# A change to a kernel

A Trainium2 kernel in raw Bass. Each change is traced through the code before it is run; then its result is given, and at the end why.

## The inputs

From the reference program:

~~~python
D_MODEL = 1024
BATCH = 1
SEQ = 512
DEPTH = 2
GRID_W = 64
CTX_LEN = 256
HEAD_DIM = 64
ATT_HEADS = (D_MODEL // 2) // HEAD_DIM
ATT_KV_HEADS = ATT_HEADS // 4
ATT_GROUP = ATT_HEADS // ATT_KV_HEADS
ATT_WIDTH = ATT_HEADS * HEAD_DIM
KV_WIDTH = ATT_KV_HEADS * HEAD_DIM
WINDOW = 128
BLOCK = 128
ROPE_BASE = 10000.0
RWKV_HEADS = (D_MODEL // 2) // HEAD_DIM
RWKV_WIDTH = RWKV_HEADS * HEAD_DIM
DECAY_LORA = 64
ICLR_LORA = 64
GATE_LORA = 128
MLP_HIDDEN = 4 * D_MODEL
N_EVEN = (DEPTH + 1) // 2
N_ODD = DEPTH // 2
NORM_EPS = 1e-6
GN_EPS = 64e-5
ATT_SPLITS = (ATT_WIDTH, KV_WIDTH, KV_WIDTH)
RWKV_SPLITS = (RWKV_WIDTH, RWKV_WIDTH, RWKV_WIDTH, DECAY_LORA, DECAY_LORA, ICLR_LORA, ICLR_LORA, GATE_LORA)
ATT_IN_WIDTH = ATT_WIDTH + 2 * KV_WIDTH
RWKV_IN_WIDTH = 3 * RWKV_WIDTH + 2 * DECAY_LORA + 2 * ICLR_LORA + GATE_LORA
AB_IN_WIDTH = ATT_IN_WIDTH + RWKV_IN_WIDTH
MIX_WIDTH = ATT_WIDTH + RWKV_WIDTH
F32 = jnp.float32
_drawn_inputs = setup_inputs
def setup_inputs(seed: int = 0) -> dict:
    key = jax.random.key(seed)
    ks = jax.random.split(key, 26)
    D = D_MODEL
    def nrm(k, shape, s):
        return jax.random.normal(k, shape, F32) * s
    return {
        'x': nrm(ks[0], (BATCH, SEQ, D), 1.0),
        'c': nrm(ks[1], (BATCH, D), 1.0),
        'ctx': nrm(ks[2], (BATCH, CTX_LEN, D), 1.0),
        'c_ctx': nrm(ks[3], (D,), 1.0),
        'mod_w': nrm(ks[4], (DEPTH, D, 6 * D), 0.5 * D ** -0.5),
        'mod_b': nrm(ks[5], (DEPTH, 6 * D), 0.02),
        'norm_g': 1.0 + nrm(ks[6], (DEPTH, 4, D), 0.02),
        'mlp_w1': nrm(ks[7], (DEPTH, D, MLP_HIDDEN), D ** -0.5),
        'mlp_w2': nrm(ks[8], (DEPTH, MLP_HIDDEN, D), MLP_HIDDEN ** -0.5),
        'ab_w_in': nrm(ks[9], (N_EVEN, D, AB_IN_WIDTH), D ** -0.5),
        'ab_w_out': nrm(ks[10], (N_EVEN, MIX_WIDTH, D), MIX_WIDTH ** -0.5),
        'att_sink': nrm(ks[11], (N_EVEN, ATT_HEADS), 0.5),
        'rwkv_mu': jax.random.uniform(ks[12], (N_EVEN, RWKV_IN_WIDTH), F32, 0.0, 1.0),
        'rwkv_w0': nrm(ks[13], (N_EVEN, 2, RWKV_WIDTH), 0.5),
        'rwkv_w2': nrm(ks[14], (N_EVEN, 2, DECAY_LORA, RWKV_WIDTH), 0.5 * DECAY_LORA ** -0.5),
        'rwkv_a0': nrm(ks[15], (N_EVEN, 2, RWKV_WIDTH), 0.5),
        'rwkv_a2': nrm(ks[16], (N_EVEN, 2, ICLR_LORA, RWKV_WIDTH), 0.5 * ICLR_LORA ** -0.5),
        'rwkv_g2': nrm(ks[17], (N_EVEN, GATE_LORA, RWKV_WIDTH), GATE_LORA ** -0.5),
        'rwkv_kk': 0.85 + nrm(ks[18], (N_EVEN, RWKV_WIDTH), 0.05),
        'rwkv_ka': 1.0 + nrm(ks[19], (N_EVEN, RWKV_WIDTH), 0.05),
        'rwkv_rk': nrm(ks[20], (N_EVEN, RWKV_HEADS, HEAD_DIM), 0.1),
        'rwkv_ln_w': 1.0 + nrm(ks[21], (N_EVEN, RWKV_WIDTH), 0.02),
        'rwkv_ln_b': nrm(ks[22], (N_EVEN, RWKV_WIDTH), 0.02),
        'conv_w_in': nrm(ks[23], (N_ODD, D, 3 * D), D ** -0.5),
        'conv_w': nrm(ks[24], (N_ODD, 3, D), 3.0 ** -0.5),
        'conv_w_out': nrm(ks[25], (N_ODD, D, D), D ** -0.5),
    }
def setup_inputs(seed=0):
    import zlib
    import numpy as np
    out = dict(_drawn_inputs(seed))
    spreads = {}
    factors = {'norm_g': 2.715,
     'att_sink': 64.0,
     'rwkv_w2': 2.894,
     'rwkv_kk': 61.21,
     'rwkv_ka': 2.758,
     'rwkv_ln_w': 38.814,
     'rwkv_ln_b': 34.924}
    for name, (base, spread) in spreads.items():
        noise = np.random.default_rng([zlib.crc32(name.encode()), seed]).standard_normal(out[name].shape)
        drawn = base * np.exp(spread * noise) if base else spread * noise
        out[name] = __import__('jax').numpy.asarray(drawn.astype(out[name].dtype))
    for name, factor in factors.items():
        out[name] = (out[name] * factor).astype(out[name].dtype)
    return out
~~~

## The kernel

This version passes the check below. Parts that the changes do not touch are left out, as marked.

~~~python
_PRM = [("modb0", 48), ("modb1", 48), ("g00", 8), ("g01", 8), ("g02", 8), ("g03", 8), ("g10", 8), ("g11", 8),
        ("g12", 8), ("g13", 8), ("mu", 15), ("w0", 8), ("a0", 8), ("kk", 4), ("ka", 4), ("rk", 4), ("lnw", 4),
        ("lnb", 4), ("cw", 24), ("sink", 8), ("c", 16)]
_CST = [("ident", 128), ("ones", 128), ("onesh", 128), ("scan", 768), ("nupper", 64), ("upper_eq", 64), ("nlvl1", 64),
        ("eye64", 64), ("lvl", 5 * 64), ("fold", 2)]
_CSA = [("rot", 128), ("cos", 512), ("sin", 512), ("band_lo", 128), ("band_hi", 128)]
def _columns(table):
    at, out = 0, {}
    for name, n in table:
        out[name] = (at, n)
        at += n
    return out, at
# ... lines 13 to 34 left out
def build(nc, A):
# ... lines 36 to 40 left out
    MUL, ADD, SUB, MAX, MIN = ALU.mult, ALU.add, ALU.subtract, ALU.max, ALU.min
    P = 128
    T = A["x"].shape[2]
    C = A["ctx"].shape[2]
    KT = A["x"].shape[1]
    N = C + T
    D = KT * P
    EPS, GN_EPS = 1e-6, 64e-5
    DECAY = 0.6065306597126334
    HD = 64
    PAIRS = 4
    Q = 64
    G = 2 * N // P
    GD = N // P
    GC = C // P
    NBLK = A["w"].shape[0]
    S_IN, S_MOD, S_OUT, S_MLP0, S_CIN, S_COUT, S_MLP1 = 0, 11, 35, 39, 71, 83, 87
# ... lines 58 to 61 left out
    csa_at, NCSA = _columns(_CSA)
# ... lines 63 to 67 left out
    def sb(stack, name, shape, dt=F32):
        return stack.enter_context(nc.sbuf_tensor(own(name), shape, dt))
    until_rwkv, until_mlp = ExitStack(), ExitStack()
    signals = {until_rwkv: [], until_mlp: [], top: []}
    def sems(stack, *names):
        out = [stack.enter_context(nc.semaphore(own(n))) for n in names]
        signals[stack] += out
        return out
# ... lines 76 to 78 left out
    class Chain:
        def __init__(self, eng, sem):
            self.eng, self.sem, self.n = eng, sem, 0
        def __call__(self, ins):
            self.n += 1
            ins.then_inc(self.sem, 1)
            self.eng.wait_ge(self.sem, self.n)
# ... lines 86 to 89 left out
    raw = [sb(top, f"raw{s}", [P, KT, 256]) for s in range(2)]
# ... lines 91 to 96 left out
    def bank(i, lo=0, hi=512):
        return psum[i // 2][:, (i % 2) * 512 + lo:(i % 2) * 512 + hi]
    def K(name, lo=0, hi=None):
        a, n = cst_at[name]
        return cst[:, a + lo:a + (n if hi is None else hi)]
# ... lines 102 to 104 left out
    def R(name, lo=0, hi=None):
        a, n = prm_at[name]
        return prm[:, a + lo:a + (n if hi is None else hi)]
    raw_loaded = sems(top, "raw_loaded0", "raw_loaded1")
    hi_ready = sems(top, "hi_ready0", "hi_ready1")
    split_ready = sems(top, "split_ready0", "split_ready1")
    mod_used = sems(top, "mod_used0", "mod_used1")
    tile_done = [sems(top, f"tile_done{s}0", f"tile_done{s}1") for s in range(2)]
    tile_free = [sems(top, f"tile_free{s}0", f"tile_free{s}1") for s in range(2)]
    def is_mod(n):
        return S_MOD <= n < S_OUT
    def nth(n):
        return sum(is_mod(m) == is_mod(n) for m in range(n % 2, n + 1, 2))
    def keep_warm(n, out, width=512):
        for _ in range(n):
            nc.tensor.matmul(out[:, 0:width], K("ones"), cst[:, 0:width], start=True, stop=True)
    TG = T // P
# ... lines 122 to 130 left out
    def sp_load(sp, n, up=0):
        sp.dma_start(raw[n % 2][:].rearrange("p k m -> p (k m)"), A["w"][n + up]).then_inc(raw_loaded[n % 2], 16)
    def sp_next(sp, n, up=0):
# ... lines 134 to 169 left out
    qT, rT = yb[:, 0:PAIRS, :], yb[:, PAIRS:KT, :]
    attT = qT
    kk2 = sb(mix, "kk2", [P, 2, PAIRS, N])
    kT, kkT = kk2[:, 0], kk2[:, 1]
    mixed_in = sb(mix, "mixed_in", [P, (PAIRS + 2) * N + T])
    vT = mixed_in[:, 0:PAIRS * N].rearrange("p (a n) -> p a n", n=N)
    lora = mixed_in[:, PAIRS * N:(PAIRS + 2) * N].rearrange("p (a n) -> p a n", n=N)
    gT = mixed_in[:, (PAIRS + 2) * N:]
    lw = sb(mix, "lw", [P, PAIRS, 2, P])
    att_in = ExitStack()
    att_buf = sb(att_in, "att_buf", [P, NCSA + 2 * N])
# ... lines 181 to 198 left out
        S = sems(until_rwkv, "const_in", "x_in", "cst_in", "csig", "cs_ready", "eps_ready", "early_used", "rows_ready", "folded",
                 "mod_ready", "sq_ready", "sq_used", "acc_ready", "ssum_done", "total_ready", "root_ready", "inv_ready",
                 "rst_done", "hf_ready", "hs_ready", "hhi_ready", "h_even", "h_odd", "dve_chain")
# ... lines 202 to 210 left out
            def _(sp):
                sp.dma_start(prm[:], A["prm"]).then_inc(const_in, 16)
                for n in range(EARLY - 1):
                    sp.dma_start(early[n], A["wm0"][n]).then_inc(early_in[n], 16)
                sp.wait_ge(early_used, 1)
                sp_load(sp, S_IN)
                sp.wait_ge(early_used, 2)
                sp.dma_start(early[EARLY - 1], A["wm0"][EARLY - 1]).then_inc(early_in[EARLY - 1], 16)
                sp.wait_ge(early_used, EARLY)
                sp_load(sp, S_IN + 1)
                sp_next(sp, S_IN)
# ... lines 222 to 349 left out
            def _(pool):
                pool_lo(pool, S_IN, W)
                for k in range(1, KT, 2):
                    pool.wait_ge(hhi_ready, k + 1)
                    nc.gpsimd.tensor_tensor(hT[1][:, k], hf[k % 4], hT[0][:, k].bitcast(F32), SUB)\
                        .then_inc(h_odd, 1)
                pool_lo(pool, S_IN + 1, W)
    xs = x[:].rearrange("p k t -> p (k t)")
# ... lines 358 to 363 stand in the diff
        nb = sb(st, "nb", [P, N + 2])
# ... lines 365 to 372 stand in the diff
            + [(vT[:, i, :], 0) for i in range(4)] + [(lora[:, i, :], 0) for i in range(2)] + [(gT[:], C)]
        mixed_tiles = [4, 5, 6, 7] + list(range(10, 21))
        NB = S_MOD - S_IN
# ... lines 376 to 379 left out
        with nc.Block() as block:
            @block.sync
            def _(sp):
# ... lines 383 to 389 stand in the diff
                sp.wait_ge(roped, PAIRS + 1)
                sp.wait_ge(tile_free[0][0], nth(S_IN + 4))
                for lo, hi in ((0, HD), (HD, P)):
                    sp.dma_start(key_swap[lo:hi], key_rot[P - hi:P - lo]).then_inc(swap_in, 16)
                sp.wait_ge(swap_in, 32)
                sp.wait_ge(later_in, 16 * PAIRS)
            @block.tensor
            def _(pe):
                def in_turn(n, tiles, spans):
                    s = n % 2
                    pe.wait_ge(split_ready[s], nth(n))
                    for m in range(tiles):
                        pe.wait_ge(tile_free[(n - 1) % 2][m], nth(n - 1))
                        for k in range(KT):
                            for w, e in ((0, 0), (0, 1), (1, 0)):
                                for lo, hi in spans:
# ... lines 406 to 412 stand in the diff
                    for g in range(GD):
# ... lines 414 to 417 left out
                    last.then_inc(kspread, 1)
                for n in range(S_IN + 1, S_MOD):
# ... lines 420 to 442 left out
                    if n == SUM_AT:
                        for p in range(PAIRS):
                            pe.wait_ge(ksq_ready, p + 1)
                            for g in range(GD):
                                at = 2 * (p * GD + g)
# ... lines 448 to 456 left out
            def _(pool):
                with pool.Fori(0, (NB - 3) // 2) as turn:
                    up = 2 * turn
                    for j in range(2):
                        pool_lo(pool, S_IN + 2 + j, W, up)
# ... lines 462 to 467 stand in the diff
                        nc.scalar.activation(kinv[:].rearrange("p g h -> p (g h)"), ksum, ACT.Sqrt).then_inc(kroot_ready, 1)
                    for m in range(2):
                        t = 2 * (n - S_IN) + m
# ... lines 471 to 476 stand in the diff
                        if t not in mixed_tiles:
# ... lines 478 to 480 left out
                        else:
# ... lines 482 to 490 left out
                            for lo, hi in segs:
                                i = nc.scalar.activation(d[:, lo - first:hi - first], acc(n, m, lo, hi), ACT.Copy,
                                                         scale=mus[:, 0, j:j + 1])
# ... lines 494 to 505 left out
            def _(dve):
# ... lines 507 to 518 left out
                for j in range(15):
# ... lines 520 to 535 left out
                    if m or j == 14:
# ... lines 537 to 543 left out
                        if n == SUM_AT:
# ... lines 545 to 547 left out
                            nc.vector.reciprocal(flat, flat).then_inc(kinv_ready, 1)
                        if n in INV_AT:
                            for p in range(2 * INV_AT.index(n), 2 * INV_AT.index(n) + 2):
                                dve.wait_ge(kspread, p + 1)
                                nc.vector.scalar_tensor_tensor(kkT[:, p, :], kT[:, p, :], R("kk", p, p + 1),
# ... lines 553 to 562 stand in the diff
        s_done, banded, max_ready, exp_ready, pt_done, pt_ready, o_done, o_ready, ot_done, dve_chain = S
        units = [(i, b, h) for i in range(PAIRS) for b in range(NQ) for h in range(2)]
        NU = len(units)
        def keys(b):
            return [j for j in (b - 1, b, b + 1) if 0 <= j < NQ]
        def width(u):
            return (2 + len(keys(units[u][1]))) * P
        def transposed_at(u, c):
            return bank(4 + u % 2, c * P, (c + 1) * P) if c < 4 else bank(6 + u % 2, 0, P)
# ... lines 572 to 579 stand in the diff
                    act.wait_ge(max_ready, u + 1)
                    if u >= 2:
# ... lines 582 to 584 left out
                    nc.scalar.activation(pr[u % 2][:, 0:width(u)], psum[u % 2][:, 0:width(u)], ACT.Exp,
                                         bias=nmx[:, e:e + 1], scale=HD ** -0.5,
                                         accum_out=rs[:, e:e + 1]).then_inc(exp_ready, 1)
                    nc.scalar.activation(es[:, e:e + 1], R("sink", 2 * i + h, 2 * i + h + 1), ACT.Exp,
                                         bias=nmx[:, e:e + 1], scale=1.0).then_inc(exp_ready, 1)
# ... lines 590 to 599 left out
                for u in range(NU + 1):
                    if u < NU:
# ... lines 602 to 608 stand in the diff
                def scores(u):
                    i, b, h = units[u]
# ... lines 611 to 616 left out
                    at = C + js[0] * P
# ... lines 618 to 663 left out
            def _(dve):
                link = Chain(dve, dve_chain)
                bands = [0]
                def maximum(u):
# ... lines 668 to 676 left out
                            bands[0] += 1
                    dve.wait_ge(banded, bands[0])
# ... lines 679 to 684 stand in the diff
                    link(nc.vector.tensor_tensor(den[:, e:e + 1], rs[:, e:e + 1], es[:, e:e + 1], ADD))
                    link(nc.vector.reciprocal(den[:, e:e + 1], den[:, e:e + 1]))
                def output(u):
                    i, b, h = units[u]
                    e = u % 4
                    dve.wait_ge(o_done, u + 1)
                    nc.vector.tensor_scalar(oS[:, i, b, h * HD:(h + 1) * HD], out_at(u), den[:, e:e + 1], None,
# ... lines 692 to 757 stand in the diff
        kind = ORDER[i][0] in BY_ACT
        before = sum((k in BY_ACT) == kind for k, _ in ORDER[:i + 1])
        return (b_act, NACT * p + before) if kind else (b_dve, NDVE * p + before)
    def ring(i, b, lo=0, hi=384):
# ... lines 762 to 769 stand in the diff
    with nc.Block() as block:
        @block.sync
        def _(sp):
            for n in range(S_MOD, S_OUT):
# ... lines 774 to 780 stand in the diff
                r = raw[n % 2]
                b = n - S_MOD
                pool.wait_ge(raw_loaded[n % 2], 16 * (n // 2 + 1))
                nc.gpsimd.tensor_tensor(r[:], r[:], cs[:, :, 0].unsqueeze(2).to_broadcast([P, KT, 256]), MUL)\
                    .then_inc(mprod_ready, 1)
# ... lines 786 to 790 left out
            def key_products(p):
# ... lines 792 to 796 left out
                i.then_inc(kpk_ready, 1)
                for d in range(2):
                    for k, lo, hi in in_order(d, kkT[:, p, :]):
                        i = nc.gpsimd.tensor_tensor(BT[:, d, lo:hi], BT[:, d, lo:hi], k, MUL)
# ... lines 801 to 807 stand in the diff
                for t in range(TURNS):
                    modulation(S_MOD + TURNS * p + t, t)
        @block.tensor
        def _(pe):
            def lora_piece(p, i):
# ... lines 813 to 821 stand in the diff
                    last = nc.tensor.transpose(ring(i, g // 3, (g % 3) * P, (g % 3 + 1) * P),
                                               src[:, g * P:(g + 1) * P], K("ident"))
                return last
            def products(i, d, kind):
                for g in range(GC if kind in ("RB", "RK") else 0, GD):
                    for c in range(2):
                        for h in range(2):
# ... lines 829 to 833 left out
                            at = (g - (GC if kind in ("RB", "RK") else 0)) * Q
# ... lines 835 to 980 left out
            def results(p):
# ... lines 982 to 1027 left out
                for d in (1, 0):
# ... lines 1029 to 1032 left out
                    for g in range(GD):
                        for c in range(2):
                            for h in range(2):
                                o = bank((6 if d == 0 else 0) + c, g * Q, (g + 1) * Q)[half(h)]
                                r = slice(h * Q, (h + 1) * Q)
                                nc.tensor.matmul(o, btt[half(c), d, g, r], EF[half(c), d, g, h, 1, :], start=True,
                                                 stop=False)
# ... lines 1040 to 1047 stand in the diff
                results(p)
            pe.wait_ge(g_ready, 2 * PAIRS)
            for s in range(1, STEPS + 1):
                for d in range(2):
                    if s > 1:
                        pe.wait_ge(z_ready, 2 * STEPS * (PAIRS - 1) + 2 * (s - 2) + d + 1)
# ... lines 1054 to 1058 left out
                    last.then_inc(c_done, 1)
# ... lines 1060 to 1062 left out
        def _(act):
            def gate(p, i):
# ... lines 1065 to 1074 stand in the diff
                nc.scalar.activation(Pp[:, d, :, 1:Q + 1], AT_[:, d, :].rearrange("p (n j) -> p n j", j=Q), ACT.Exp,
# ... lines 1076 to 1083 stand in the diff
            def reversed_values(p):
                act.wait_ge(prod_ready, 2 * p + 2)
                nc.scalar.activation(Pn[:, 0, 0:C], vT[:, p, 0:C][:, ::-1], ACT.Copy)
                nc.scalar.activation(Pn[:, 0, C:N], vT[:, p, C:N][:, ::-1], ACT.Copy).then_inc(vr_ready, 1)
# ... lines 1088 to 1128 left out
            def results(p):
                for k in range(3):
# ... lines 1131 to 1134 left out
                    i.then_inc(ef_ready, 1)
                act.wait_ge(y0_done, p + 1)
                own = psum[2][:, :].rearrange("p (c d g j) -> p d c g j", c=2, d=2, j=Q)
# ... lines 1138 to 1149 stand in the diff
                results(p)
        @block.vector
        def _(dve):
            link = Chain(dve, dve_chain)
            def wide(name, dims, lo=0, hi=None):
                m = K(name, lo, hi).unsqueeze(1).unsqueeze(1)
                return m.to_broadcast([P, *dims, Q])
            def cumulate(p, d):
                dve.wait_ge(sig_ready, NP * p + 4)
                nc.vector.tensor_tensor_scan(AT_[:, d, :], K("scan"), AT_[:, d, :], 0.0, MUL, ADD).then_inc(cum_ready, 1)
            def key_sums(p):
                dve.wait_ge(kpk_ready, p + 1)
                link(nc.vector.tensor_tensor(bs[:], KTL[:, 0, C:N], KTL[:, 1, C:N][:, ::-1], ADD))
                nc.vector.scalar_tensor_tensor(bs[:], bs[:], R("rk", p, p + 1), rT[:, p, :], MUL, MUL).then_inc(bs_ready, 1)
            def scaled_keys(p):
                dve.wait_ge(exp_ready, 4 * p + 4)
                dve.wait_ge(bs_ready, p + 1)
                nc.vector.tensor_tensor(KTL[:], KTL[:], Pn[:], MUL).then_inc(prod_ready, 1)
                dve.wait_ge(bb_ready, p + 1)
                nc.vector.tensor_tensor(BT[:], BT[:], Pn[:], MUL).then_inc(prod_ready, 1)
            def decayed(p):
                dve.wait_ge(exp_ready, 4 * p + 4)
                nc.vector.tensor_copy(PC[:, p % 3, :], Pp[:].rearrange("p d n j -> p (d n) j")[:, :, Q])
                nc.vector.tensor_tensor(AT_[:, 0, :].rearrange("p (n j) -> p n j", j=Q),
                                        kkT[:, p, :].rearrange("p (n j) -> p n j", j=Q), Pp[:, 0, :, 0:Q], MUL)
                for k, lo, hi in in_order(1, kkT[:, p, :]):
                    o = AT_[:, 1, lo:hi].rearrange("p (g c j) -> p g c j", c=2, j=Q)[:, :, ::-1, :]
                    i = nc.vector.tensor_tensor(o, k.rearrange("p (g c j) -> p g c j", c=2, j=Q),
                                                Pp[:, 1, lo // Q:hi // Q, 0:Q].rearrange("p (g c) j -> p g c j", c=2), MUL)
                i.then_inc(at_ready, 1)
            def receptance(p):
                r = rT[:, p, :]
                for d in range(2):
                    i = nc.vector.tensor_tensor(RT[:, d, :].rearrange("p (n j) -> p n j", j=Q),
                                                (r[:, ::-1] if d else r).rearrange("p (n j) -> p n j", j=Q),
                                                Pp[:, d, C // Q:NCH, 1:Q + 1], MUL)
                i.then_inc(rt_ready, 1)
# ... lines 1187 to 1254 left out
            def features(p):
                key_sums(p)
                scaled_keys(p)
                decayed(p)
            def results(p):
# ... lines 1260 to 1282 left out
                nc.vector.tensor_tensor(o, own[:, 1], o, ADD).then_inc(y0_ready, 1)
                for d in (1, 0):
                    dve.wait_ge(g_done, 2 * p + 2 - d)
                    pc = PC[:, p % 3, NCH * d:NCH * d + NCH].rearrange("p (g c) -> p c g", c=2)
# ... lines 1287 to 1298 stand in the diff
                results(p)
            for s in range(1, STEPS + 1):
                for d in range(2):
                    dve.wait_ge(c_done, STEPS * (PAIRS - 1) + 2 * (s - 1) + d + 1)
                    nc.vector.scalar_tensor_tensor(Z[:, d, s - 1, :], bank(6 + d, (s % 2) * Q, (s % 2 + 1) * Q),
                                                   PC[:, (PAIRS - 1) % 3, NCH * d + s:NCH * d + s + 1],
                                                   GP[:, d, s * Q:(s + 1) * Q], MUL, ADD).then_inc(z_ready, 1)
# ... lines 1306 to 1311 stand in the diff
    h = [sb(out_proj, f"ho{i}", [P, KT, T], F32R) for i in range(2)]
    with ExitStack() as st:
# ... lines 1314 to 1316 left out
        S = sems(top, "mean_done", "yc_ready", "gsq_ready", "gsum_done", "root_ready", "ginv_ready", "gate_done", "gated",
# ... lines 1318 to 1324 left out
            def _(sp):
                for j in range(2):
                    sp_next(sp, S_OUT + j)
                sp.wait_ge(x_back, 16)
# ... lines 1329 to 1408 left out
            def _(pool):
                pool_lo(pool, S_OUT, W)
                pool.wait_ge(hi_made, 1)
                nc.gpsimd.tensor_tensor(h[1][:, 0:PAIRS, :], attT, h[0][:, 0:PAIRS, :].bitcast(F32), SUB)\
                    .then_inc(lo_made, 1)
                for i in range(PAIRS):
                    pool.wait_ge(hi_made, i + 2)
                    nc.gpsimd.tensor_tensor(h[1][:, PAIRS + i, :], rT[:, i, :], h[0][:, PAIRS + i, :].bitcast(F32),
                                            SUB).then_inc(lo_made, 1)
# ... lines 1418 to 1438 left out
                def _(dve):
                    beside(dve)
            if squares:
                @block.vector
                def _(dve):
                    for t in range(KT):
                        n = n0 + t // 2
                        dve.wait_ge(tile_free[n % 2][t % 2], nth(n))
                        squares.add(dve, t)
            ahead = following is not None
            @block.sync
            def _(sp):
                with sp.Fori(0, nb // 2 - 1 + ahead) as turn:
                    up = 2 * turn
                    for j in range(2):
                        sp_next(sp, n0 + 2 + j, up)
            @block.gpsimd
            def _(pool):
                with pool.Fori(0, nb // 2 - 1 + ahead) as turn:
                    up = 2 * turn
                    for j in range(2):
                        pool_lo(pool, n0 + 2 + j, W, up)
            @block.tensor
            def _(pe):
                pe_block(pe, n0 + 1, W, h, parts=one)
                with pe.Fori(0, nb // 2 - 1) as turn:
                    up = 2 * turn
                    for j in range(2):
                        pe_block(pe, n0 + 2 + j, W, h, up=up, parts=one)
                if squares:
                    squares.over_channels(pe)
                if ahead:
                    following(pe)
# ... lines 1472 to 1503 left out
                    def _(sp):
                        for j in range(2):
                            sp_next(sp, n0 + j)
# ... lines 1507 to 1538 left out
                    def _(pe):
                        pe.wait_ge(inv_ready, 1)
                        over_partitions(pe, rcol[:, 0, :], bank(6)).then_inc(rst_done, 1)
# ... lines 1542 to 1618 left out
                def _(pool):
                    if rounds == 2:
                        pool_lo(pool, n0, W)
                    if rounds == 2:
                        pool_lo(pool, n0 + 1, W)
                        for k in range(1, KT, 2):
                            pool.wait_ge(hhi_ready, k + 1)
                            nc.gpsimd.tensor_tensor(h[1][:, k], hf[k % 4][:], h[0][:, k].bitcast(F32), SUB)\
                                .then_inc(h_odd, 1)
    def mlp(n0, last_phase, late=None):
        with ExitStack() as st:
            if late is not None:
                mraw = sb(st, "mraw", [P, KT, 256])
                mprod = sb(st, "mprod", [P, KT, 256])
                L = sems(top, "mraw_loaded", "mprod_free", "mprod_ready", "mprod_half", "mprod_quarter")
# ... lines 1634 to 1641 left out
            with nc.Block() as block:
# ... lines 1643 to 1725 left out
                def _(dve):
# ... lines 1727 to 1755 left out
                        quarter(up + 8, False)
                    quarter(NB - 8, False, True)
# ... lines 1758 to 1764 stand in the diff
    h = [sb(tail, f"hm{i}", [P, KT, T], F32R) for i in range(2)]
    late_stack = ExitStack()
# ... lines 1767 to 1772 left out
    with ExitStack() as st:
        gates = sb(st, "gates", [P, 2 * KT, T])
        u = sb(st, "u", [P, KT, T + 2])
        S = sems(top, "c_ready", "chi_ready", "clo_ready", "conv_chain")
# ... lines 1777 to 1818 left out
def kernel(**inputs):
# ... lines 1820 to 1824 left out
    T, C, D = v["x"].shape[1], v["ctx"].shape[1], v["x"].shape[2]
# ... lines 1826 to 1856 left out
    at, n = _columns(_PRM)
    prm = np.concatenate([parts[name].reshape(128, -1) for name, _ in _PRM], axis=1)
    assert prm.shape == (128, n)
    lw = np.stack([v["rwkv_w2"][0], v["rwkv_a2"][0]], 0).reshape(2, 128, 4, 128).transpose(2, 1, 0, 3)
# ... lines 1861 to 1868 left out
    A = {k: nc.dram_tensor(k + "_in", a.shape, mybir.dt.from_np(a.dtype), kind="ExternalInput").ap()
         for k, a in arrays.items()}
# ... lines 1871 to 1875 left out
~~~

## The check

Each version is built for the chip and then run in the instruction-level simulator with its race detector on. The run must end, and the outputs must be finite and agree with the reference within bounds. A version can fail by a data race, a semaphore race, a deadlock, NaN or inf, wrong values, a read of memory that it has not written, or a refusal by the build. The simulator fills memory that was never written with NaN and refuses most reads of bytes that still belong to an earlier tile.

## Change 1, to the kernel above

~~~diff
--- before.py
+++ after.py
@@ -358,6 +358,32 @@
     key_rot, key_swap, rope0, rope1 = xs[:, 0:N], xs[:, N:2 * N], xs[:, 3 * N:3 * N + T], xs[:, 3 * N + T:3 * N + 2 * T]
     vtok = xs[:, 2 * N:3 * N].rearrange("p (g c) -> p g c", c=P)
     neg_sink = small[:, 32:40]
+    NCH = N // Q
+    GL = GD - GC
+    TURNS = (S_OUT - S_MOD) // PAIRS
+    LVL = 5
+    STEPS = NCH - 2
+    PIECES = [(kind, seg, d) for kind in range(2) for seg in range(2) for d in range(2)]
+    SEG = ((0, C), (C, N))
+    NP = len(PIECES)
+    LORA_BANK = (1, 2, 3, 4, 5, 6, 7, 1)
+    sigma = [raw[kind][:].rearrange("p k m -> p (k m)")[:, 0:2 * N].rearrange("p (d n) -> p d n", d=2) for kind in range(2)]
+    g2 = lw[:].rearrange("p a k m -> p (a k m)")[:, 0:PAIRS * P]
+    names = ("lora_done", "sig_ready", "cum_ready", "exp_ready", "kp_ready", "kpk_ready", "bb_ready", "prod_ready",
+             "at_ready", "rt_ready", "vr_ready", "bs_ready", "bonus_done", "bonus_ready", "mod_done", "mod_added",
+             "mprod_ready", "b_item", "b_act", "b_dve", "b_done", "x_ready", "s1_done", "w_ready", "t_done", "xt_ready",
+             "s2_done", "xf_ready", "ef_done", "ef_ready", "rp_done", "rp_ready", "am_done", "am_ready",
+             "y0_done", "y0a_ready", "y0_ready", "g_done", "g_ready", "c_done", "z_ready", "y_done", "y_ready",
+             "dve_chain", "ones_ready", "ksum_ready")
+    g2_in, = sems(until_mlp, "g2_in")
+    S = sems(until_mlp, *names, "x_back")
+    (lora_done, sig_ready, cum_ready, exp_ready, kp_ready, kpk_ready, bb_ready, prod_ready, at_ready, rt_ready,
+     vr_ready, bs_ready, bonus_done, bonus_ready, mod_done, mod_added, mprod_ready, b_item, b_act, b_dve, b_done,
+     x_ready, s1_done, w_ready, t_done, xt_ready, s2_done, xf_ready, ef_done, ef_ready, rp_done, rp_ready,
+     am_done, am_ready, y0_done, y0a_ready, y0_ready, g_done, g_ready, c_done, z_ready, y_done, y_ready, dve_chain,
+     ones_ready, ksum_ready, x_back) = S
+    def in_order(d, ap):
+        return ((ap[:, 0:N], 0, N),) if d == 0 else ((ap[:, 0:C][:, ::-1], 0, C), (ap[:, C:N][:, ::-1], C, N))
     Q_AT, K_AT, SUM_AT, INV_AT = S_IN + 2, S_IN + 5, S_IN + 7, (S_IN + 8, S_IN + 9)
     with ExitStack() as st:
         pad = [sb(st, f"pad{i}", [P, N + 4]) for i in range(2)]
@@ -365,8 +391,8 @@
         kinv = sb(st, "kinv", [P, PAIRS * GD, 2])
         mus = small[:, 2:32].rearrange("p (a j) -> p a j", a=2)
         S = sems(until_rwkv, "csa_in", "later_in", "swap_in", "mus_ready", "pad_ready", "pad_used", "mixed", "rot_done", "roped",
-                 "vt_done", "ksq_ready", "ksum_done", "kroot_ready", "kinv_ready", "kspread", "knormed", "dve_chain")
-        (csa_in, later_in, swap_in, mus_ready, pad_ready, pad_used, mixed, rot_done, roped, vt_done, ksq_ready, ksum_done,
+                 "vt_done", "tanh_ready", "ksq_ready", "ksum_done", "kroot_ready", "kinv_ready", "kspread", "knormed", "dve_chain")
+        (csa_in, later_in, swap_in, mus_ready, pad_ready, pad_used, mixed, rot_done, roped, vt_done, tanh_ready, ksq_ready, ksum_done,
          kroot_ready, kinv_ready, kspread, knormed, dve_chain) = S
         dest = [(qT[:, i, :], C) for i in range(4)] + [(rT[:, i, :], C) for i in range(4)] \
             + [(kvT[:, i, :], 0) for i in range(2)] + [(kT[:, i, :], 0) for i in range(4)] \
@@ -383,7 +409,7 @@
                 sp.dma_start(csa[:], A["csa"]).then_inc(csa_in, 16)
                 for i in range(PAIRS):
                     sp.dma_start(lw[:, i], A["lw"][i]).then_inc(later_in, 16)
-                with sp.Fori(0, (NB - 1) // 2) as turn:
+                with sp.Fori(0, (NB - 3) // 2) as turn:
                     up = 2 * turn
                     for j in range(2):
                         sp_next(sp, S_IN + 1 + j, up)
@@ -406,7 +432,24 @@
                                     last = nc.tensor.matmul(acc(n, m, lo, hi), W[w][s][:, k, m * P:(m + 1) * P],
                                                             hT[e][:, k, lo:hi], start=k == w == e == 0,
                                                             stop=(k == KT - 1 and w == 1))
+                            if n == S_MOD - 1 and k == 2:
+                                lora_pieces()
                         last.then_inc(tile_done[s][m], 1)
+                def lora_pieces():
+                    pe.wait_ge(later_in, 16 * PAIRS)
+                    pe.wait_ge(tile_free[(S_MOD - 2) % 2][1], nth(S_MOD - 2))
+                    pe.wait_ge(tanh_ready, 1)
+                    for i, (kind, seg, d) in enumerate(PIECES):
+                        if i == 3:
+                            pe.wait_ge(knormed, PAIRS)
+                        if i == 4:
+                            pe.wait_ge(mixed, 14)
+                        if i == NP - 1:
+                            pe.wait_ge(sig_ready, 1)
+                        lo, hi = SEG[seg]
+                        r = slice(d * HD, (d + 1) * HD)
+                        nc.tensor.matmul(bank(LORA_BANK[i], 0, hi - lo), lw[r, 0, kind, :], lora[r, kind, lo:hi],
+                                         start=True, stop=True).then_inc(lora_done, 1)
                 def spread(p):
                     if p >= 2:
                         pe.wait_ge(knormed, p - 1)
@@ -462,6 +505,17 @@
                 pool_lo(pool, S_MOD - 1, W)
             @block.scalar
             def _(act):
+                def gates():
+                    act.wait_ge(mixed, 13)
+                    nc.scalar.activation(lora[:, 0, :], lora[:, 0, :], ACT.Tanh).then_inc(tanh_ready, 1)
+                    for s in range(2):
+                        act.wait_ge(split_ready[(S_MOD - 1 - s) % 2], nth(S_MOD - 1 - s))
+                    for i, (kind, seg, d) in enumerate(PIECES):
+                        lo, hi = SEG[seg]
+                        act.wait_ge(lora_done, i + 1)
+                        o = sigma[kind][:, d, lo:hi]
+                        nc.scalar.activation(o[:, ::-1] if d else o, bank(LORA_BANK[i], 0, hi - lo), ACT.Sigmoid,
+                                             bias=R("a0" if kind else "w0", 4 * d, 4 * d + 1)).then_inc(sig_ready, 1)
                 for n in range(S_IN, S_MOD):
                     if n == SUM_AT + 1:
                         act.wait_ge(ksum_done, 1)
@@ -471,6 +525,8 @@
                         if t > 20:
                             act.sem_inc(tile_free[n % 2][1], 1)
                             continue
+                        if t == 20:
+                            gates()
                         act.wait_ge(tile_done[n % 2][m], nth(n))
                         d, first = dest[t]
                         segs = ((0, C), (C, N))[first > 0:]
@@ -553,10 +609,28 @@
                                                                psum[2 + p % 2][:, 0:N], MUL, MUL).then_inc(knormed, 1)
     proj.close()
     NQ = T // P
+    rw_sb = ExitStack()
+    AT_, BT, KTL = (sb(rw_sb, n, [P, 2, N]) for n in ("at", "bt", "kt"))
+    RT = sb(rw_sb, "rt", [P, 2, T])
+    Pp = sb(rw_sb, "Pp", [P, 2, NCH, Q + 1])
+    Pn = sb(rw_sb, "Pn", [P, 2, N])
+    bs = sb(rw_sb, "bs", [P, T])
+    oka = sb(rw_sb, "oka", [P, PAIRS])
+    PC = sb(rw_sb, "PC", [P, 3, 2 * NCH])
+    AM = sb(rw_sb, "AM", [P, 2, GD, 2, 2, Q])
+    btt, ktt, vtt = (sb(rw_sb, n, [P, 2, GD, P]) for n in ("b_tok", "k_tok", "v_tok"))
+    XM = sb(rw_sb, "XM", [P, 2, 2, GD, 2, Q])
+    XT, MT = XM[:, 0], XM[:, 1]
+    RKT = sb(rw_sb, "RKT", [P, 2, GL, 2, Q])
+    Rp = att_buf[:, 0:2 * T].rearrange("p (d t) -> p d t", d=2)
+    Z = sb(rw_sb, "Z", [P, 2, STEPS, Q])
+    msum = att_buf[:, NCSA:NCSA + TURNS * 256].rearrange("p (t m) -> p t m", m=256)
     with ExitStack() as st:
-        pr = [sb(st, f"prob{i}", [P, 5 * P]) for i in range(2)]
-        pt = [sb(st, f"probT{i}", [P, 5 * P]) for i in range(2)]
-        oS = sb(st, "oS", [P, PAIRS, NQ, P])
+        shared = AM[:].rearrange("p d g h w j -> p (d g h w j)")
+        pr = [shared[:, i * 5 * P:(i + 1) * 5 * P] for i in range(2)]
+        pt = [shared[:, (2 + i) * 5 * P:(3 + i) * 5 * P] for i in range(2)]
+        oS = XM[:].rearrange("p a d g h j -> p (a d g h j)")[:, 0:PAIRS * NQ * P].rearrange("p (a b c) -> p a b c",
+                                                                                          b=NQ, c=P)
         mx, nmx, rs, es, den = (sb(st, n, [P, 4]) for n in ("mx", "nmx", "rs", "es", "den"))
         S = sems(until_rwkv, "s_done", "banded", "max_ready", "exp_ready", "pt_done", "pt_ready", "o_done", "o_ready", "ot_done",
                  "dve_chain")
@@ -572,8 +646,68 @@
         def out_at(u):
             return bank(6 + u % 2, P, P + HD)
         with nc.Block() as block:
+            @block.sync
+            def _(sp):
+                sp.wait_ge(kp_ready, 1)
+                sp.wait_ge(bb_ready, 1)
+                sp_load(sp, S_MOD)
+                sp.wait_ge(cum_ready, 2)
+                sp_load(sp, S_MOD + 1)
+            @block.gpsimd
+            def _(pool):
+                nc.gpsimd.memset(Pp[:].rearrange("p d n j -> p (d n) j")[:, :, 0:1], 1.0)
+                pool.wait_ge(kp_ready, 1)
+                for d in range(2):
+                    for k, lo, hi in in_order(d, kT[:, 0, :]):
+                        i = nc.gpsimd.tensor_tensor(KTL[:, d, lo:hi], KTL[:, d, lo:hi], k, MUL)
+                i.then_inc(kpk_ready, 1)
+                for d in range(2):
+                    for k, lo, hi in in_order(d, kkT[:, 0, :]):
+                        i = nc.gpsimd.tensor_tensor(BT[:, d, lo:hi], sigma[1][:, d, lo:hi], k, MUL)
+                i.then_inc(bb_ready, 1)
+                pool.wait_ge(kpk_ready, 1)
+                nc.gpsimd.tensor_tensor(bs[:], KTL[:, 0, C:N], KTL[:, 1, C:N][:, ::-1], ADD).then_inc(ksum_ready, 1)
+                pool.wait_ge(exp_ready, 4)
+                pool.wait_ge(ksum_ready, 1)
+                nc.gpsimd.tensor_tensor(KTL[:], KTL[:], Pn[:], MUL).then_inc(prod_ready, 1)
+                pool.wait_ge(bb_ready, 1)
+                nc.gpsimd.tensor_tensor(BT[:], BT[:], Pn[:], MUL).then_inc(prod_ready, 1)
+                nc.gpsimd.tensor_copy(PC[:, 0, :], Pp[:].rearrange("p d n j -> p (d n) j")[:, :, Q])
+                nc.gpsimd.tensor_tensor(AT_[:, 0, :].rearrange("p (n j) -> p n j", j=Q),
+                                        kkT[:, 0, :].rearrange("p (n j) -> p n j", j=Q), Pp[:, 0, :, 0:Q], MUL)
+                for k, lo, hi in in_order(1, kkT[:, 0, :]):
+                    i = nc.gpsimd.tensor_tensor(AT_[:, 1, lo:hi].rearrange("p (g c j) -> p g c j", c=2, j=Q)[:, :, ::-1, :],
+                                                k.rearrange("p (g c j) -> p g c j", c=2, j=Q),
+                                                Pp[:, 1, lo // Q:hi // Q, 0:Q].rearrange("p (g c) j -> p g c j", c=2), MUL)
+                i.then_inc(at_ready, 1)
+                for d in range(2):
+                    i = nc.gpsimd.tensor_tensor(RT[:, d, :].rearrange("p (n j) -> p n j", j=Q),
+                                                (rT[:, 0, ::-1] if d else rT[:, 0, :]).rearrange("p (n j) -> p n j", j=Q),
+                                                Pp[:, d, C // Q:NCH, 1:Q + 1], MUL)
+                i.then_inc(rt_ready, 1)
             @block.scalar
             def _(act):
+                def first_pair(u):
+                    if u in (2, 3):
+                        d = u - 2
+                        act.wait_ge(ones_ready, 1)
+                        i = nc.scalar.activation(KTL[:, d], sigma[1][:, d], ACT.Identity, scale=R("ka", 0, 1),
+                                                 bias=oka[:, 0:1])
+                        if d:
+                            i.then_inc(kp_ready, 1)
+                    if u in (8, 12):
+                        d = (u - 8) // 4
+                        act.wait_ge(cum_ready, d + 1)
+                        nc.scalar.activation(Pp[:, d, :, 1:Q + 1], AT_[:, d, :].rearrange("p (n j) -> p n j", j=Q),
+                                             ACT.Exp, scale=-DECAY).then_inc(exp_ready, 1)
+                    if u in (9, 13):
+                        d = (u - 9) // 4
+                        nc.scalar.activation(Pn[:, d, :], AT_[:, d, :], ACT.Exp, scale=DECAY).then_inc(exp_ready, 1)
+                    if u == 27:
+                        act.wait_ge(prod_ready, 2)
+                        nc.scalar.activation(Pn[:, 0, 0:C], vT[:, 0, 0:C][:, ::-1], ACT.Copy)
+                    if u == 28:
+                        nc.scalar.activation(Pn[:, 0, C:N], vT[:, 0, C:N][:, ::-1], ACT.Copy).then_inc(vr_ready, 1)
                 def exponentials(u):
                     i, b, h = units[u]
                     e = u % 4
@@ -602,7 +736,7 @@
                         exponentials(u)
                     if u >= 1:
                         transposed(u - 1)
-                nc.scalar.activation(lora[:, 0, :], lora[:, 0, :], ACT.Tanh)
+                    first_pair(u)
                 nc.scalar.activation(gT[:], gT[:], ACT.Sigmoid)
             @block.tensor
             def _(pe):
@@ -679,6 +813,13 @@
                     link(nc.vector.reduce_max(mx[:, e:e + 1], t[:, 0:width(u)], AX.X))
                     nc.vector.tensor_scalar(nmx[:, e:e + 1], mx[:, e:e + 1], -(HD ** -0.5),
                                             neg_sink[:, 2 * i + h:2 * i + h + 1], MUL, MIN).then_inc(max_ready, 1)
+                def decay_sums(i):
+                    d, n = i // 4, N // 4
+                    lo = (i % 4) * n
+                    j = nc.vector.tensor_tensor_scan(AT_[:, d, lo:lo + n], K("scan", lo, lo + n),
+                                                     sigma[0][:, d, lo:lo + n], 0.0, MUL, ADD)
+                    if i % 4 == 3:
+                        j.then_inc(cum_ready, 1)
                 def denominator(u):
                     e = u % 4
                     dve.wait_ge(exp_ready, 2 * u + 2)
@@ -692,66 +833,31 @@
                                             MUL).then_inc(o_ready, 1)
                 maximum(0)
                 maximum(1)
+                nc.vector.tensor_scalar(oka[:], R("ka"), -1.0, 1.0, MUL, ADD).then_inc(ones_ready, 1)
                 for u in range(NU):
                     denominator(u)
                     if u + 2 < NU:
                         maximum(u + 2)
                     if u >= 1:
                         output(u - 1)
+                    if 2 <= u < 10:
+                        decay_sums(u - 2)
                 output(NU - 1)
                 for i in range(PAIRS):
                     dve.wait_ge(ot_done, i + 1)
                     nc.vector.tensor_copy(attT[:, i, :], bank(i))
-    att_in.close()
-    NCH = N // Q
-    GL = GD - GC
-    TURNS = (S_OUT - S_MOD) // PAIRS
-    LVL = 5
-    STEPS = NCH - 2
-    drw, rw_sb = ExitStack(), ExitStack()
-    g2 = sb(drw, "g2", [P, PAIRS * P])
-    AT_, BT, KTL = (sb(rw_sb, n, [P, 2, N]) for n in ("at", "bt", "kt"))
-    RT = sb(rw_sb, "rt", [P, 2, T])
-    Pp = sb(rw_sb, "Pp", [P, 2, NCH, Q + 1])
-    Pn = sb(rw_sb, "Pn", [P, 2, N])
-    bs = sb(rw_sb, "bs", [P, T])
-    oka = sb(rw_sb, "oka", [P, PAIRS])
-    PC = sb(rw_sb, "PC", [P, 3, 2 * NCH])
-    AM = sb(rw_sb, "AM", [P, 2, GD, 2, 2, Q])
-    btt, ktt, vtt = (sb(rw_sb, n, [P, 2, GD, P]) for n in ("b_tok", "k_tok", "v_tok"))
-    XT, MT = (sb(rw_sb, n, [P, 2, GD, 2, Q]) for n in ("XT", "MT"))
-    RKT = sb(rw_sb, "RKT", [P, 2, GL, 2, Q])
-    Rp = sb(rw_sb, "Rp", [P, 2, T])
-    Z = sb(rw_sb, "Z", [P, 2, STEPS, Q])
-    msum = sb(rw_sb, "msum", [P, TURNS, 256])
     LT = xs[:, 0:2 * N].rearrange("p (d g q j) -> p d g q j", d=2, g=GD, q=2)
     X = xs[:, 2 * N:4 * N].rearrange("p (d g q j) -> p d g q j", d=2, g=GD, q=2)
     EF = xs[:, 0:4 * N].rearrange("p (d g h w j) -> p d g h w j", d=2, g=GD, h=2, w=2)
     RBT = xs[:, 4 * N:4 * N + 2 * T].rearrange("p (d g h j) -> p d g h j", d=2, g=GL, h=2)
     W1 = MT
     Am, GP = kk2[:, :, 0, :], kk2[:, :, 1, :]
-    names = ("lora_done", "sig_ready", "cum_ready", "exp_ready", "kp_ready", "kpk_ready", "bb_ready", "prod_ready",
-             "at_ready", "rt_ready", "vr_ready", "bs_ready", "bonus_done", "bonus_ready", "mod_done", "mod_added",
-             "mprod_ready", "b_item", "b_act", "b_dve", "b_done", "x_ready", "s1_done", "w_ready", "t_done", "xt_ready",
-             "s2_done", "xf_ready", "ef_done", "ef_ready", "rp_done", "rp_ready", "am_done", "am_ready",
-             "y0_done", "y0a_ready", "y0_ready", "g_done", "g_ready", "c_done", "z_ready", "y_done", "y_ready",
-             "dve_chain", "ones_ready", "pc_ready")
-    g2_in, = sems(until_mlp, "g2_in")
-    S = sems(until_mlp, *names, "x_back")
-    (lora_done, sig_ready, cum_ready, exp_ready, kp_ready, kpk_ready, bb_ready, prod_ready, at_ready, rt_ready,
-     vr_ready, bs_ready, bonus_done, bonus_ready, mod_done, mod_added, mprod_ready, b_item, b_act, b_dve, b_done,
-     x_ready, s1_done, w_ready, t_done, xt_ready, s2_done, xf_ready, ef_done, ef_ready, rp_done, rp_ready,
-     am_done, am_ready, y0_done, y0a_ready, y0_ready, g_done, g_ready, c_done, z_ready, y_done, y_ready, dve_chain,
-     ones_ready, pc_ready, x_back) = S
     PAIR_OF = (2, 1, 0, 3)
     ORDER = (("v", 0), ("M", 0), ("v", 1), ("M", 1), ("L", 0), ("a", 0), ("LT", 0), ("a", 1), ("L", 1), ("b", 0),
              ("LT", 1), ("MV", 0), ("RB", 0), ("MV", 1), ("RK", 0), ("b", 1), ("RB", 1), ("k", 0), ("RK", 1), ("k", 1))
     BY_ACT = ("a", "b", "k", "v", "MV")
     NACT = sum(kind in BY_ACT for kind, _ in ORDER)
     NDVE = len(ORDER) - NACT
-    PIECES = [(kind, seg, d) for kind in range(2) for seg in range(2) for d in range(2)]
-    SEG = ((0, C), (C, N))
-    NP = len(PIECES)
     def half(i):
         return slice(i * Q, (i + 1) * Q)
     def evacuated(p, i):
@@ -762,8 +868,6 @@
         return bank(2 * PAIR_OF[i % 4] + b, lo, hi)
     def both_banks(k, n=384):
         return psum[k][:, :].rearrange("p (b w) -> p b w", b=2)[:, :, 0:n]
-    def in_order(d, ap):
-        return ((ap[:, 0:N], 0, N),) if d == 0 else ((ap[:, 0:C][:, ::-1], 0, C), (ap[:, C:N][:, ::-1], C, N))
     def natural_chunks(ap, d):
         m = ap.rearrange("p (m j) -> p m j", j=Q)
         return (m if d == 0 else m[:, ::-1, :]).rearrange("p (g c) j -> p c g j", c=2)
@@ -774,7 +878,7 @@
                 sp_next(sp, n)
             sp.wait_ge(g_done, 2 * PAIRS)
             sp.dma_start(x[:], A["x"]).then_inc(x_back, 16)
-            sp.dma_start(g2[:], A["g2"]).then_inc(g2_in, 16)
+            sp.dma_start(g2, A["g2"]).then_inc(g2_in, 16)
         @block.gpsimd
         def _(pool):
             def modulation(n, t):
@@ -801,7 +905,8 @@
                 i.then_inc(bb_ready, 1)
             reset(pool, until_rwkv)
             for p in range(PAIRS):
-                key_products(p)
+                if p:
+                    key_products(p)
                 pool.wait_ge(at_ready, p + 1)
                 if p:
                     pool.wait_ge(mod_done, p)
@@ -813,9 +918,9 @@
                 kind, seg, d = PIECES[i]
                 lo, hi = SEG[seg]
                 r = slice(d * HD, (d + 1) * HD)
-                if p and i:
+                if i:
                     pe.wait_ge(sig_ready, NP * p + i)
-                nc.tensor.matmul(bank(7 if p else i, 0, hi - lo), lw[r, p, kind, :], lora[r, kind, lo:hi], start=True, stop=True)\
+                nc.tensor.matmul(bank(7, 0, hi - lo), lw[r, p, kind, :], lora[r, kind, lo:hi], start=True, stop=True)\
                     .then_inc(lora_done, 1)
             def token_major(i, src):
                 for g in range(GD):
@@ -1040,8 +1145,6 @@
                                 last = nc.tensor.matmul(o, ktt[half(c), d, g, r], vtt[half(c), d, g, r], start=False,
                                                         stop=True)
                     last.then_inc(g_done, 1)
-            for i in range(NP):
-                lora_piece(0, i)
             for p in range(PAIRS):
                 chunk_matrices(p)
                 inverse(p)
@@ -1065,10 +1168,10 @@
                 kind, seg, d = PIECES[i]
                 lo, hi = SEG[seg]
                 act.wait_ge(lora_done, NP * p + i + 1)
-                if p and i == 0:
+                if i == 0:
                     act.wait_ge(b_done, p)
                 o = (BT if kind else AT_)[:, d, lo:hi]
-                nc.scalar.activation(o[:, ::-1] if d else o, bank(7 if p else i, 0, hi - lo), ACT.Sigmoid,
+                nc.scalar.activation(o[:, ::-1] if d else o, bank(7, 0, hi - lo), ACT.Sigmoid,
                                      bias=R("a0" if kind else "w0", 4 * d + p, 4 * d + p + 1)).then_inc(sig_ready, 1)
             def exponentials(p, d):
                 act.wait_ge(cum_ready, 2 * p + d + 1)
@@ -1076,8 +1179,6 @@
                                      scale=-DECAY).then_inc(exp_ready, 1)
                 nc.scalar.activation(Pn[:, d, :], AT_[:, d, :], ACT.Exp, scale=DECAY).then_inc(exp_ready, 1)
             def keys(p):
-                if p == 0:
-                    act.wait_ge(ones_ready, 1)
                 act.wait_ge(sig_ready, NP * p + NP)
                 nc.scalar.activation(KTL[:], BT[:], ACT.Identity, scale=R("ka", p, p + 1), bias=oka[:, p:p + 1])\
                     .then_inc(kp_ready, 1)
@@ -1138,12 +1239,6 @@
                 nc.scalar.activation(natural_chunks(rT[:, p, :], 0), own[:, 0], ACT.Copy).then_inc(y0a_ready, 1)
                 if p < PAIRS - 1:
                     reversed_values(p + 1)
-            for i in range(NP):
-                gate(0, i)
-            keys(0)
-            exponentials(0, 0)
-            exponentials(0, 1)
-            reversed_values(0)
             for p in range(PAIRS):
                 chunk_matrices(p)
                 inverse(p)
@@ -1287,12 +1382,7 @@
                     nc.vector.tensor_tensor(GP[:, d, :].rearrange("p (g c j) -> p c g j", c=2, j=Q),
                                             both_banks(3 if d == 0 else 0).rearrange("p b (g j) -> p b g j", j=Q),
                                             pc.unsqueeze(3).to_broadcast([P, 2, GD, Q]), MUL).then_inc(g_ready, 1)
-            nc.vector.memset(Pp[:].rearrange("p d n j -> p (d n) j")[:, :, 0:1], 1.0)
-            nc.vector.tensor_scalar(oka[:], R("ka"), -1.0, 1.0, MUL, ADD).then_inc(ones_ready, 1)
-            cumulate(0, 0)
-            cumulate(0, 1)
-            features(0)
-            receptance(0)
+            nc.vector.scalar_tensor_tensor(bs[:], bs[:], R("rk", 0, 1), rT[:, 0, :], MUL, MUL).then_inc(bs_ready, 1)
             for p in range(PAIRS):
                 chunk_matrices(p)
                 inverse(p)
@@ -1306,6 +1396,7 @@
             state_output(PAIRS - 1)
     until_rwkv.close()
     rw_sb.close()
+    att_in.close()
     one = ((lambda s, m: 2 * s + m, (0, T)),)
     out_proj = ExitStack()
     W = [[sb(out_proj, f"wo{i}{s}", [P, KT, 256], F32R) for s in range(2)] for i in range(2)]
@@ -1758,7 +1849,6 @@
     with ExitStack() as st:
         dense(S_OUT, 4, lambda t: yb[:, t, :], W, h, SquareSum(st))
     out_proj.close()
-    drw.close()
     mix.close()
     tail = ExitStack()
     W = [[sb(tail, f"v{i}{s}", [P, KT, 256], F32R) for s in range(2)] for i in range(2)]
~~~

### Trace

1. Hunks in order.
 - @358: constants and all the until_mlp semaphores move up; adds `sigma` (views of `raw`), `g2` (view of `lw`), `in_order`, `LORA_BANK`; `ksum_ready` replaces `pc_ready`.
 - @365: adds `tanh_ready`.
 - @383: sync loop trips go from (NB-1)//2 to (NB-3)//2.
 - @406: `lora_pieces`, PSUM banks 1 to 7, `lora_done`.
 - @462, @471: ScalarE `gates`, writing `lora` and `sigma`.
 - @553: `rw_sb` opens before attention; `pr`, `pt` lie in AM, `oS` in XM, `Rp` and `msum` in `att_buf`.
 - @572: new sync and gpsimd work, ScalarE `first_pair`.
 - @602: calls it, drops the Tanh.
 - @679, @692: `oka`, `decay_sums`; old declarations removed.
 - @762 to @1138: pair 0 leaves the RWKV block.
 - @1287: only the `bs` product remains.
 - @1306, @1758: `att_in.close()` moves, `drw.close()` is removed.

2. Sizes: P=128, N=768, C=256, T=512, Q=64, NCH=12, GD=6, TURNS=6, NB=11. A `raw` slot has 8*256=2048 columns and sigma takes 1536. AM has 2*6*2*2*64=3072 columns, `pr` and `pt` take 2560. XM has 3072, `oS` takes 4*4*128=2048. NCSA=1408, so `Rp` ends at 1024 and `msum` at 1408+1536=2944, exactly the end of `att_buf`. All views fit. `att_buf` now lives through RWKV (11,776 B) while separate g2, Rp and msum (12,288 B) disappear, so RWKV-phase space does not grow.

3. Does the shorter sync loop lose a weight block? Block one loads 0 and 1, then `sp_next(sp, S_IN)`; by the pattern of two slots this fetches 2. Four trips of `sp_next(1+j, up)` cover n=1..8 and fetch 3..10. The attention block then does `sp_load(sp, S_MOD)` (11, slot 1) and `S_MOD + 1` (12, slot 0); the RWKV loop carries on at 13. Slot 1 is sigma[1], read by KTL (`kp_ready`) and BT (`bb_ready`), both waited on. Slot 0 is sigma[0], read by the scans, closed by `cum_ready` 2. No block is lost.

4. Are the `lora_pieces` ordered? They run in block n=10 after k=2. Tile 20 covers only C..N, and `LORA_BANK` avoids bank 0; the body of `acc` is left out. Piece 3 is the first in bank 4 and waits `knormed` 4. Piece 4 reads lora[:,1] and waits `mixed` 14 (tile 19 is j=13). Piece 7 reuses bank 1 after `sig_ready` 1. ScalarE writes Tanh after `mixed` 13, and PE waits `tanh_ready`. In `gates` the two `split_ready` waits (blocks 10 and 9) protect `raw`. ScalarE waits `lora_done` i+1, while PE piece 7 needs only `sig_ready` 1: no cycle appears.

5. Which semaphore does each name mean? Hunk @358 unpacks `(lora_done, sig_ready, cum_ready, exp_ready, ... dve_chain, ...) = S` from until_mlp. Later the attention part, in the same function `build`, executes `S = sems(until_rwkv, "s_done", "banded", "max_ready", "exp_ready", ...)` and the printed line `s_done, banded, max_ready, exp_ready, pt_done, pt_ready, o_done, o_ready, ot_done, dve_chain = S`. A `with` statement opens no scope. From there on, `exp_ready` is the attention semaphore. The old code unpacked the RWKV set after attention, and that unpacking is deleted. So `first_pair`, the gpsimd waits and the whole RWKV block use attention's `exp_ready` and `dve_chain`.

6. Counts on that `exp_ready`. `exponentials(u)` gives two increments: 2 after u=0, 4 after u=1. The gpsimd stream does `pool.wait_ge(exp_ready, 4)`, meant for the four decay exponentials at u=8, 9, 12, 13. It is met at u=1. What else holds gpsimd? `kp_ready` comes at u=3, followed by its own `kpk_ready`, `bb_ready` and `ksum_ready`. None depends on u=9. Then `nc.gpsimd.tensor_tensor(KTL[:], KTL[:], Pn[:], MUL)` reads both halves of Pn, whose writers are the ScalarE activations at u=9 (d=0) and u=13 (d=1). Nothing orders the ScalarE write against this gpsimd read in either direction.

7. The same holds for `tensor_copy(PC[:, 0, :], Pp...[:, :, Q])` against the ScalarE writes of Pp at u=8 and 12. It holds for gpsimd's writes of `AT_[:, 0, :]` too, against VectorE scans on turns 2 to 9 and the ScalarE reads of `AT_`. `sb` hands Pn fresh space, so the read on a likely schedule also sees bytes that Pn's own writers have not filled.

8. The other direction, VectorE. After u=8 the count is 18+1=19. At u=9 the first activation, which writes `pr` and `rs`, brings it to 20, and `dve.wait_ge(exp_ready, 2 * u + 2)` with u=9 asks for exactly 20. `denominator(9)` may read `es[:, 1:2]` while ScalarE still has the sink Exp to write. After u=13 the surplus is 4, so denominators 14 and later may read `rs` before even the first Exp of their unit. This is a second unordered pair, certain from the counts.

9. Later trouble in the RWKV block. Gpsimd executes `reset(pool, until_rwkv)`, whose set holds these two semaphores, while VectorE starts a `Chain` on `dve_chain` at n=0 with a stale value behind it. The body of `reset` is left out. If it clears `exp_ready` to 0, pair 1 asks `dve.wait_ge(exp_ready, 4 * p + 4)` = 8 with only 4 increments made by then, a hang. Both come after attention.

10. Remaining places. `g2` lands in `lw` after `g_done` 8, behind PE's last lora piece, since the Trainium skill (TensorE: Matmul & The Clock Gate) states that MATMULs complete in program order. All new gpsimd operands are in SBUF, so the no-PSUM rule holds. Scan quarters are 192 columns, three chunks of 64, and depend on `K("scan")` being zero at chunk starts; its contents are left out. VectorE's `bs` product in RWKV follows a block boundary.

11. Weighing. The loads, banks and views hold up. The rebound `exp_ready` removes the order between ScalarE's writes of Pn and Pp and gpsimd's reads, and between the sink Exp and `denominator(9)`. These unordered pairs exist on every schedule and lie in attention, ahead of the reset fault and the possible hang. A refusal of the early read of Pn is the nearest alternative. The forecast is a data race.

Verdict before the run: it fails with a data race (chance of passing: 3 in 100).

### Result

The version read memory that it had not written, or went out of bounds.

~~~text
RuntimeError: Attempt to read data for sbuf tensor Pn (id: 36) accessed memory that's potentially conflicting with
  - h1 (line 69, 
~~~

## Trying a fix

Steps 5 and 6 found this: the rebound `exp_ready` frees gpsimd's read of `Pn` (id 36) before ScalarE writes it. Its bytes still belong to `h1`, allocated through `sb`, line 69; the message is cut there. The RWKV `exp_ready` and `dve_chain` need names that survive attention.

~~~diff
--- before.py
+++ after.py
@@ -383,4 +383,5 @@
      am_done, am_ready, y0_done, y0a_ready, y0_ready, g_done, g_ready, c_done, z_ready, y_done, y_ready, dve_chain,
      ones_ready, ksum_ready, x_back) = S
+    decay_ready, rwkv_chain = exp_ready, dve_chain
     def in_order(d, ap):
         return ((ap[:, 0:N], 0, N),) if d == 0 else ((ap[:, 0:C][:, ::-1], 0, C), (ap[:, C:N][:, ::-1], C, N))
@@ -668,5 +669,5 @@
                 pool.wait_ge(kpk_ready, 1)
                 nc.gpsimd.tensor_tensor(bs[:], KTL[:, 0, C:N], KTL[:, 1, C:N][:, ::-1], ADD).then_inc(ksum_ready, 1)
-                pool.wait_ge(exp_ready, 4)
+                pool.wait_ge(decay_ready, 4)
                 pool.wait_ge(ksum_ready, 1)
                 nc.gpsimd.tensor_tensor(KTL[:], KTL[:], Pn[:], MUL).then_inc(prod_ready, 1)
@@ -700,8 +701,8 @@
                         act.wait_ge(cum_ready, d + 1)
                         nc.scalar.activation(Pp[:, d, :, 1:Q + 1], AT_[:, d, :].rearrange("p (n j) -> p n j", j=Q),
-                                             ACT.Exp, scale=-DECAY).then_inc(exp_ready, 1)
+                                             ACT.Exp, scale=-DECAY).then_inc(decay_ready, 1)
                     if u in (9, 13):
                         d = (u - 9) // 4
-                        nc.scalar.activation(Pn[:, d, :], AT_[:, d, :], ACT.Exp, scale=DECAY).then_inc(exp_ready, 1)
+                        nc.scalar.activation(Pn[:, d, :], AT_[:, d, :], ACT.Exp, scale=DECAY).then_inc(decay_ready, 1)
                     if u == 27:
                         act.wait_ge(prod_ready, 2)
@@ -847,4 +848,5 @@
                     dve.wait_ge(ot_done, i + 1)
                     nc.vector.tensor_copy(attT[:, i, :], bank(i))
+    exp_ready, dve_chain = decay_ready, rwkv_chain
     LT = xs[:, 0:2 * N].rearrange("p (d g q j) -> p d g q j", d=2, g=GD, q=2)
     X = xs[:, 2 * N:4 * N].rearrange("p (d g q j) -> p d g q j", d=2, g=GD, q=2)
~~~

Gpsimd now waits for four decay exponentials, given at turns 8, 9, 12 and 13, while attention keeps exactly two increments a unit. The RWKV block enters with four counts and an unused chain semaphore, so pair 1 reaches 8, and `reset` touches neither. No space or semaphore is added. The remaining risk is a fault this one hid: the moved pair 0 work, the `lw` and `att_buf` views, or a left-out line. A pass is likely. Chance of passing: 77 in 100.

The patched version passed the check.

The pass confirms the rebound name as the fault. The patch cures it: the read waits for both halves, and the RWKV block regains its own chain semaphore. Nothing of the change is given up. "`reset` touches neither" rests on a left-out body, though its argument is `until_rwkv`. The restored `exp_ready` and `dve_chain` were not tested apart from the renamed waits, and the patched version was not run on a chip.

## Why change 1 failed

The rule comes from the code and Python: a name holds its last assignment, and a `with` opens no scope. In the kernel before the change the RWKV unpacking stood after attention, so each phase used its own semaphores.

A chip would be harmed too. The Trainium skill's architecture page says engines run in parallel and synchronize only through semaphores, so KTL could be multiplied by stale bytes.

The trace in hindsight. Steps 5 and 6 found the cause, but step 11 ranked it as a race instead of a read of unwritten memory. Step 7 said "`sb` hands Pn fresh space" and did not follow that up; the message shows that the space had been `h1`'s. The check states that it refuses most reads of bytes that still belong to an earlier tile. Gpsimd has only a few products between u=3 and the read, while half of Pn waits for u=13, so an early read was the expected schedule.

Step 7 also set gpsimd's write of `AT_[:, 0, :]` against scans on turns 2 to 9. `decay_sums` writes `AT_[:, 0, :]` only on turns 2 to 5; turns 6 to 9 write `AT_[:, 1, :]`, which gpsimd also writes.

The counts in step 8 hold, but its second fault reaches further than the step says. After u=9 the semaphore holds 20+2=22, and `denominator(10)` asks for exactly 22. Early reads of `rs` are thus possible from unit 10, not 14. That fault and step 9's conditional hang are absent from the patched version: attention's `exp_ready` counts attention alone, and the RWKV one gets 4 per pair and is in until_mlp, outside the set given to `reset(pool, until_rwkv)`. Neither was seen in the run of the failing version, which ended at the message.

To carry over. When a change moves a semaphore unpacking above another in the same function, compare the name lists and recount each wait on a shared name. If the wait can be met before the first writer of a new tensor runs, the read may be refused before a race is reported.
